# A change to a kernel

A Trainium2 kernel in Tile. Each change is traced through the code before it is run; then its result is given, and at the end why.

## The inputs

From the reference program:

~~~python
D_MODEL = 1024
BATCH = 1
SEQ = 1024
DEPTH = 1
D_INNER = 2 * D_MODEL
D_ATTN = D_INNER // 2
D_SSM = D_INNER - D_ATTN
SB_HEAD_DIM = 64
SB_HEADS = D_ATTN // SB_HEAD_DIM
SSM_HEAD_DIM = 64
SSM_HEADS = D_SSM // SSM_HEAD_DIM
SSM_GROUPS = 2
SSM_STATE = 128
CONV_WIDTH = 4
SSD_CHUNK = 128
Q_BLOCK = 128
NORM_EPS = 1e-6
D_XBC = D_SSM + 2 * SSM_GROUPS * SSM_STATE
D_PROJ = 4 * D_ATTN + D_XBC + SSM_HEADS + D_SSM
DT_MIN = 1e-3
DT_MAX = 1e-1
kernel_name = "hybrid_stickbreak_ssd_layer"
_drawn_inputs = setup_inputs
def setup_inputs(seed: int = 0) -> dict:
    key = jax.random.key(seed)
    ks = jax.random.split(key, 16)
    f = jnp.float32
    nrm = jax.random.normal
    x = nrm(ks[0], (BATCH, SEQ, D_MODEL), f)
    c = nrm(ks[1], (BATCH, D_MODEL), f)
    w_ada = nrm(ks[2], (DEPTH, D_MODEL, 3 * D_MODEL), f) * D_MODEL ** -0.5
    b_ada = 0.02 * nrm(ks[3], (DEPTH, 3 * D_MODEL), f)
    norm_in_gain = 1.0 + 0.1 * nrm(ks[4], (DEPTH, D_MODEL), f)
    w_in = nrm(ks[5], (DEPTH, D_MODEL, D_PROJ), f) * D_MODEL ** -0.5
    conv_w = nrm(ks[6], (DEPTH, CONV_WIDTH, D_XBC), f) * CONV_WIDTH ** -0.5
    conv_b = 0.02 * nrm(ks[7], (DEPTH, D_XBC), f)
    dt0 = jnp.exp(jax.random.uniform(ks[8], (DEPTH, SSM_HEADS), f, math.log(DT_MIN), math.log(DT_MAX)))
    dt_bias = dt0 + jnp.log(-jnp.expm1(-dt0))
    a_log = jnp.log(jax.random.uniform(ks[9], (DEPTH, SSM_HEADS), f, 1.0, 16.0))
    d_skip = 1.0 + 0.1 * nrm(ks[10], (DEPTH, SSM_HEADS), f)
    sb_norm_gain = 1.0 + 0.1 * nrm(ks[11], (DEPTH, D_ATTN), f)
    ssm_norm_gain = 1.0 + 0.1 * nrm(ks[12], (DEPTH, D_SSM), f)
    w_out = nrm(ks[13], (DEPTH, D_INNER, D_MODEL), f) * D_INNER ** -0.5
    norm_f_gain = 1.0 + 0.1 * nrm(ks[14], (D_MODEL,), f)
    return {"x": x, "c": c, "w_ada": w_ada, "b_ada": b_ada, "norm_in_gain": norm_in_gain,
            "w_in": w_in, "conv_w": conv_w, "conv_b": conv_b, "dt_bias": dt_bias,
            "a_log": a_log, "d_skip": d_skip, "sb_norm_gain": sb_norm_gain,
            "ssm_norm_gain": ssm_norm_gain, "w_out": w_out, "norm_f_gain": norm_f_gain}
def setup_inputs(seed=0):
    import zlib
    import numpy as np
    out = dict(_drawn_inputs(seed))
    spreads = {}
    factors = {'conv_b': 7.982, 'd_skip': 4.35}
    for name, (base, spread) in spreads.items():
        noise = np.random.default_rng([zlib.crc32(name.encode()), seed]).standard_normal(out[name].shape)
        drawn = base * np.exp(spread * noise) if base else spread * noise
        out[name] = jnp.asarray(drawn.astype(out[name].dtype))
    for name, factor in factors.items():
        out[name] = (out[name] * factor).astype(out[name].dtype)
    return out
~~~

## The kernel

This version passes the check below. Parts that the changes do not touch are left out, as marked.

~~~python
from contextlib import ExitStack, nullcontext
import concourse.bass as bass
import concourse.tile as tile
from concourse import mybir
from concourse.masks import make_identity
from concourse._compat import with_exitstack
F32 = mybir.dt.float32
F32R = mybir.dt.float32r
AF = mybir.ActivationFunctionType
ALU = mybir.AluOpType
AX = mybir.AxisListType
P = 128
S = 1024
D = 1024
KT = 8
TB = 8
HALF = 512
DP = 6672
EPS = 1e-6
C_Q, C_K, C_V, C_Z, C_XBC, C_DT, C_ZS = 0, 1024, 2048, 3072, 4096, 5632, 5648
@with_exitstack
def hybrid_layer_kernel(
# ... lines 23 to 40 left out
):
    nc = tc.nc
    pinned = [False]
    def K(ins):
        return tc.keep_in_program_order(ins) if pinned[0] else ins
    class Engine:
        def __init__(self, eng):
            self.eng = eng
        def __getattr__(self, name):
            op = getattr(self.eng, name)
            return lambda *args, **kw: K(op(*args, **kw))
    V, A, G, SP = Engine(nc.vector), Engine(nc.scalar), Engine(nc.gpsimd), Engine(nc.sync)
    T = nc.tensor
    cp = ctx.enter_context(tc.tile_pool(name="cp", bufs=1))
    hp = ctx.enter_context(tc.tile_pool(name="hp", bufs=1))
    wp = ctx.enter_context(tc.tile_pool(name="wp", bufs=2))
    sp = ctx.enter_context(tc.tile_pool(name="sp", bufs=2))
    dr = ctx.enter_context(tc.tile_pool(name="dr", bufs=1, space=bass.MemoryType.DRAM))
    pj = ctx.enter_context(tc.tile_pool(name="pj", bufs=2, space=bass.MemoryType.PSUM))
    pz = ctx.enter_context(tc.tile_pool(name="pz", bufs=4, space=bass.MemoryType.PSUM))
    pt = ctx.enter_context(tc.tile_pool(name="pt", bufs=1, space=bass.MemoryType.PSUM))
    pv = ctx.enter_context(tc.tile_pool(name="pv", bufs=1, space=bass.MemoryType.PSUM))
    uid = [0]
    def mk(pool, tag, shape, dtype=F32, bufs=None):
        uid[0] += 1
        kw = {} if bufs is None else {"bufs": bufs}
        return pool.tile(shape, dtype, tag=tag, name=f"{tag}_{uid[0]}", **kw)
    def const(name, shape, dtype=F32):
        return cp.tile(shape, dtype, tag=name, name=name)
    def big(dtype=F32):
        return mk(sp, "big", [P, S], dtype, bufs=8)
    def duo(dtype=F32):
        return mk(sp, "be", [P, 2, S], dtype, bufs=4)
    def bank(pool, tag):
        return mk(pool, tag, [P, HALF])
    rows = mk(sp, "cbm", [P, 2, P], bufs=2)[:, 0, :]
# ... lines 77 to 112 left out
    def late_consts():
        tmp4, dsk, dtb, alog = (late_at[n] for n in ("tmp4", "dsk", "dtb", "alog"))
        trigt = tmp4[:, 0, :]
        G.affine_select(out=trigt, in_=ones, compare_op=ALU.is_gt, fill=0.0, base=0,
                        pattern=[[-1, P]], channel_multiplier=1)
        dsk_rows = tmp4[0:8, 2, :]
        V.tensor_copy(dsk_rows.rearrange("k (e r) -> k e r", e=2),
                      dsk.unsqueeze(2).broadcast_to([8, 2, 64]))
        pr = bank(pv, "pv")
        K(T.transpose(pr[:, :76], tmp4[0:76, 1, :], ident[0:76, 0:76]))
        V.tensor_copy(cols[:, 32:108], pr[:, :76])
        pr = bank(pv, "pv")
        K(T.transpose(pr[:, :8], dsk_rows, ident[0:8, 0:8]))
        dcol = const("dcol", [P, 8])
# ... lines 127 to 133 left out
    def run(gen):
        for _ in gen:
            pass
    def chain(*gens):
        for g_ in gens:
            yield from g_
    def weave(*parts, until_first=False):
        live = [[g_, tot, 0.0] for g_, tot in parts]
        head = live[0]
        while live if not until_first else head in live:
            it = min(live, key=lambda z: z[2] / z[1])
            try:
                it[2] += next(it[0])
            except StopIteration:
                live.remove(it)
    h_hi, h_lo = [None] * KT, [None] * KT
    def wtile(dtype, tag):
        return mk(wp, tag, [P, 544], dtype, bufs={"raw": 2, "whi": 4, "wlo": 4}[tag])
    def split(raw, n, room=None):
        hi, lo = room or (wtile(F32R, "whi")[:, :n], wtile(F32R, "wlo")[:, :n])
        if pinned[0]:
            V.tensor_copy(hi, raw[:, :n])
        else:
            A.copy(hi, raw[:, :n])
        (V if pinned[0] else G).tensor_tensor(lo, raw[:, :n], hi.bitcast(F32), op=ALU.subtract)
        return hi, lo
    def load_f(col, tag="raw"):
        return [load_piece(("f", col, g), tag) for g in range(2)]
    def split_f(halves):
        return [split(raw, HALF) for raw in halves]
    pieces, ready, raws, asked = [], [], [], []
    at = {"split": 0, "wide": 0, "done": 0}
    row, stored = {}, set()
    def load_piece(piece, tag="raw"):
        kind, a, g = piece[0], piece[1], piece[2]
        raw = wtile(F32, tag)
        if kind == "f":
            src = w_in[0][g * HALF:(g + 1) * HALF, a:a + P].rearrange("(k p) f -> p k f", p=P)
            SP.dma_start(raw[:, :HALF].rearrange("p (k f) -> p k f", f=P), src)
        elif kind == "v":
            src = w_in[0][2 * g * P:2 * (g + 1) * P, C_V + a * 256:C_V + (a + 1) * 256]
            SP.dma_start(raw[:, :HALF].rearrange("p (k f) -> p k f", f=256),
                         src.rearrange("(k p) f -> p k f", p=P))
        elif kind == "g":
            SP.dma_start(raw[:, :HALF], w_ada[0][a * P:(a + 1) * P, 2048 + g * HALF:2048 + (g + 1) * HALF])
        elif kind == "b":
            SP.dma_start(raw[0:1, :HALF], b_ada[:, 2048 + g * HALF:2048 + (g + 1) * HALF])
        else:
# ... lines 182 to 185 left out
    def load_upto(n):
        while len(raws) < min(len(pieces), n):
            asked.append(clock[0])
            raws.append(load_piece(pieces[len(raws)]))
    def ahead(now=False):
        n = at["split"]
# ... lines 192 to 197 left out
        raw = raws[n]
        if kind in "gb":
            sl = slice(g * HALF, (g + 1) * HALF)
            if kind == "b":
                gate = row["sum"][0:1, sl]
                V.tensor_tensor(gate, gate, raw[0:1, :], op=ALU.add)
            elif a == 0:
                if g == 0:
                    row["sum"] = mk(sp, "sq", [P, S], bufs=2)
# ... lines 207 to 210 left out
        else:
            if at["wide"] - at["done"] == 5:
                return False
            room = [mk(sp, "st", [P, HALF], F32R, bufs=2) for _ in range(2)] if at["wide"] % 5 == 4 else None
            ready.append(split(raw, HALF, room))
            at["wide"] += 1
        at["split"] += 1
        after(2.0, lambda: load_upto(n + 3))
        return True
    def take(n):
        while len(ready) < n:
            assert ahead(True)
        got = ready[:n]
        del ready[:n]
        return got
    def used(n=1):
        at["done"] += n
    def mm_f(ps, wts, k, b):
        ws = slice(k % 4 * P, (k % 4 + 1) * P)
        whi, wlo = wts[k // 4]
        for n, (w, h) in enumerate(((whi, h_hi[k]), (whi, h_lo[k]), (wlo, h_hi[k]))):
            K(T.matmul(ps, w[:, ws], h[:, b * HALF:(b + 1) * HALF],
                       start=(k == 0 and n == 0), stop=(k == KT - 1 and n == 2)))
    def inproj_f(col, evac, between=None):
        wts = take(2) if pinned[0] else split_f(load_f(col))
        for b in range(2):
            ps = bank(pj, "pj")
            for k in range(KT):
                mm_f(ps, wts, k, b)
                if pinned[0]:
                    ahead()
                    if b and k % 4 == 3:
                        used()
                yield 0.7
            evac(b, ps)
            if between:
                yield between(b)
    def inproj_v(vc, with_dt, v_tiles, dt_raw, extra=None):
# ... lines 249 to 256 left out
                raw = wtile(F32, "raw")
# ... lines 258 to 266 left out
        for i in range(TB):
            ps = bank(pj, "pj")
            ts_ = slice(i * P, (i + 1) * P)
            for k in range(KT):
# ... lines 271 to 289 left out
    def v_alloc():
        return [mk(sp, "v", [P, S], bufs=3) for _ in range(2)]
# ... lines 292 to 299 left out
    def load_x(i):
        xt[i] = big()
        SP.dma_start(xt[i], x[0, i * P:(i + 1) * P, :])
    HOMES = (("hl", range(0, 4)), ("hl", range(4, 8)), ("bc", None), ("be", None))
    aws = {}
    def load_ada(c_):
        tag, at_ = HOMES[c_]
        tiles_ = []
        for n in range(4):
            if tag == "hl":
                t_ = hp.tile([P, S], F32, tag=f"hl{at_[n]}", name=f"aw{c_}_{n}")
            elif tag == "bc":
                t_ = mk(sp, "bc", [P, S], bufs=4)
            else:
                if n % 2 == 0:
                    both = duo()
                t_ = both[:, n % 2]
            t_ = t_.rearrange("p (k s f) -> p k s f", k=2, s=2)
            for e in range(2):
                SP.dma_start(t_[:, :, e, :],
                             w_ada[0][2 * n * P:2 * (n + 1) * P, e * D + c_ * 256:e * D + (c_ + 1) * 256]
                             .rearrange("(k p) f -> p k f", p=P))
            tiles_.append(t_)
        aws[c_] = tiles_
    w_raw, w_hi, w_lo = [None] * KT, [None] * KT, [None] * KT
    spare = []
    def load_w4(k):
        if k >= 6:
            w_raw[k] = wtile(F32, "raw")[:, :HALF]
        else:
            if k % 2 == 0:
                spare.append(mk(sp, "v", [P, 2, HALF], bufs=3))
            w_raw[k] = spare[-1][:, k % 2]
        SP.dma_start(w_raw[k], w_in[0][k * P:(k + 1) * P, C_XBC:C_XBC + HALF])
    w_far = {}
    def split_w4(k):
        if k < 4:
            w_hi[k], w_lo[k] = wtile(F32R, "whi")[:, :HALF], wtile(F32R, "wlo")[:, :HALF]
        else:
            if k == 4:
                w_far["lo"] = duo(F32R)
            if k % 2 == 0:
                w_far["hi"] = mk(sp, "sq", [P, 2, HALF], F32R, bufs=2)
            w_hi[k] = w_far["hi"][:, k % 2]
            w_lo[k] = w_far["lo"][:, k // 2 % 2, k % 2 * HALF:(k % 2 + 1) * HALF]
        A.copy(w_hi[k], w_raw[k])
    def split_lo(k):
        V.tensor_tensor(w_lo[k], w_raw[k], w_hi[k].bitcast(F32), op=ALU.subtract)
# ... lines 348 to 364 left out
    def norm_x(i):
        junk = mk(sp, "om", [P, 1028], bufs=2)
        A.activation(junk[:, :S], xt[i], AF.Square, accum_out=ssq[:, i:i + 1])
        A.activation(rstd[:, i:i + 1], ssq[:, i:i + 1], AF.Sqrt, scale=1.0 / D, bias=eps_t[:, 0:1])
        V.reciprocal(rstd[:, i:i + 1], rstd[:, i:i + 1])
        V.tensor_scalar_mul(xt[i], xt[i], rstd[:, i:i + 1])
    sums = mk(sp, "th", [P, 2, HALF], bufs=1)
    pas = {}
    def ada_mm(c_, n=0, last=True):
        if n == 0:
            pas[c_] = bank(pj, "pj")
        for q in range(4):
            K(T.matmul(pas[c_][32 * q:32 * q + 32, :], cact32[:, 4 * n + q, :],
                       aws[c_][2 * n + q // 2][:, q % 2].rearrange("p s f -> p (s f)"),
                       start=(n == 0), stop=last))
    def ada_sum(c_, kks=range(4, 8), join=True):
        acc_ = sums[:, c_ % 2]
        for kk in kks:
            aw_ = aws[c_][kk // 2][:, kk % 2].rearrange("p s f -> p (s f)")
            if kk == 4:
                V.tensor_scalar_mul(acc_, aw_, cact[:, kk:kk + 1])
            else:
                V.scalar_tensor_tensor(acc_, aw_, cact[:, kk:kk + 1], acc_, op0=ALU.mult, op1=ALU.add)
        if join:
            V.tensor_tensor(acc_, acc_, pas[c_], op=ALU.add)
    def ada_turn(c_):
        pa = bank(pj, "pj")
        for n in range(4):
            K(T.matmul(pa[:, n:n + 1], sums[:, c_ % 2, n * P:(n + 1) * P], ones[:, 0:1], start=True, stop=True))
        return pa
    def ada_add(c_, pa):
        k2 = slice(2 * c_, 2 * c_ + 2)
        V.tensor_tensor(shc[:, k2], pa[:, 0:2], cols[:, 8 + 2 * c_:10 + 2 * c_], op=ALU.add)
        V.tensor_tensor(gsc[:, k2], pa[:, 2:4], cols[:, 16 + 2 * c_:18 + 2 * c_], op=ALU.add)
        V.scalar_tensor_tensor(gsc[:, k2], gsc[:, k2], 1.0, cols[:, 24 + 2 * c_:26 + 2 * c_],
                               op0=ALU.add, op1=ALU.mult)
    hfs = duo()
    n_mod = [0]
    def turn_x(k, hb, ptt=None, qs=range(4)):
        if ptt is None:
            ptt = bank(pt, "pt") if n_mod[0] % 2 else bank(pv, "pv")
            n_mod[0] += 1
        for q in qs:
            K(T.transpose(ptt[:, q * P:(q + 1) * P], xt[hb * 4 + q][:, k * P:(k + 1) * P], ident))
        return ptt
    def modulate(k, hb, ptt=None, c0=0, c1=HALF, full_v=False):
        ptt = turn_x(k, hb) if ptt is None else ptt
        if hb == 0 and c0 == 0:
            h_hi[k] = hp.tile([P, S], F32R, tag=f"hh{k}", name=f"hh{k}")
            h_lo[k] = hp.tile([P, S], F32R, tag=f"hl{k}", name=f"hl{k}")
        sl = slice(hb * HALF + c0, hb * HALF + c1)
        n = 2 * hb + k % 2
        hf = hfs[:, n // 2, n % 2 * HALF + c0:n % 2 * HALF + c1]
        A.activation(h_hi[k][:, sl], ptt[:, c0:c1], AF.Identity, scale=gsc[:, k:k + 1], bias=shc[:, k:k + 1])
        if full_v:
            V.tensor_scalar(hf, ptt[:, c0:c1], gsc[:, k:k + 1], shc[:, k:k + 1], op0=ALU.mult, op1=ALU.add)
        else:
            A.activation(hf, ptt[:, c0:c1], AF.Identity, scale=gsc[:, k:k + 1], bias=shc[:, k:k + 1])
        V.tensor_tensor(h_lo[k][:, sl], hf, h_hi[k][:, sl].bitcast(F32), op=ALU.subtract)
    us = []
    def mm_h(k, hb, fs_=range(4), c0=0, c1=HALF):
        sl = slice(hb * HALF + c0, hb * HALF + c1)
        terms = ((w_hi[k], h_hi[k]), (w_lo[k], h_hi[k]), (w_hi[k], h_lo[k]))
        todo = [(f, n) for n in range(3) for f in fs_]
        if k == KT - 1 or (k, hb) == (0, 1):
            todo.sort()
        for f, n in todo:
            if k == 0 and n == 0 and c0 == 0:
                acc[f] = bank(pz, "pz")
            w, h = terms[n]
            K(T.matmul(acc[f][:, c0:c1], w[:, f * P:(f + 1) * P], h[:, sl],
                       start=(k == 0 and n == 0 and c0 == 0), stop=(k == KT - 1 and n == 2)))
            if k == KT - 1 and n == 2:
                if hb == 0:
                    us.append(conv_buf(f >= 2))
                conv_in(us[f], hb, acc[f])
    def conv_in(u, b, ps):
        A.copy(u[:, 3 + b * HALF:3 + (b + 1) * HALF], ps)
    def conv_buf(wide=False):
        u = duo().rearrange("p u s -> p (u s)") if wide else mk(sp, "om", [P, 1028], bufs=2)
        G.memset(u[:, 0:3], 0.0)
        return u
    acc = {}
    def fillers(n):
        pf = bank(pz, "pz")
        for _ in range(n):
            K(T.matmul(pf[:, :P], ident, ident, start=True, stop=True))
    fillers(6)
    norm_x(0)
    ada_mm(0, 0, False)
    pts = [bank(pv, "pv"), bank(pt, "pt")]
    def turn_pair(i):
        for k in range(2):
            turn_x(k, 0, pts[k], (i,))
# ... lines 459 to 528 left out
    def conv_post(j, u, dst):
        A.activation(dst, u[:, 3:3 + S], AF.Identity, scale=cw[:, 36 + j:37 + j], bias=cw[:, 48 + j:49 + j])
        for tap in range(2, -1, -1):
            V.scalar_tensor_tensor(dst, u[:, tap:tap + S], cw[:, 12 * tap + j:12 * tap + j + 1],
                                   dst, op0=ALU.mult, op1=ALU.add)
        th = mk(sp, "th", [P, S], bufs=1)
        A.activation(th, dst, AF.Tanh)
        V.scalar_tensor_tensor(dst, th, 1.0, dst, op0=ALU.add, op1=ALU.mult)
    def conv_tile(j, dst):
        box = []
        def evac(b, ps):
            if b == 0:
                box.append(conv_buf())
            conv_in(box[0], b, ps)
        yield from inproj_f(C_XBC + j * P, evac)
        conv_post(j, box[0], dst)
    u_d = dr.tile([KT, P, S], F32, tag="u_d", name="u_d")
    y_d = dr.tile([KT, P, S], F32, tag="y_d", name="y_d")
# ... lines 547 to 556 left out
    def xs_tiles(js):
        for j in js:
            xs[j] = big()
            yield from conv_tile(j, xs[j])
    def bc_tiles(g):
        Cg[g] = mk(sp, "bc", [P, S], bufs=4)
        yield from conv_tile(10 + g, Cg[g])
        Bg[g] = mk(sp, "bc", [P, S], bufs=4)
        yield from conv_tile(8 + g, Bg[g])
# ... lines 566 to 577 left out
    NT = 10
# ... lines 579 to 589 left out
    V.tensor_tensor(ld, dt_t, aneg.unsqueeze(1).broadcast_to([P, TB, 16]), op=ALU.mult)
    pr = bank(pt, "pt")
    K(T.matmul(pr[:, 0:P], tri, ldf, start=True, stop=True))
    K(T.matmul(pr[:, P:2 * P], trigt, ldf, start=True, stop=True))
# ... lines 594 to 599 left out
    acT_d = dr.tile([P, P], F32, tag="acT_d", name="acT_d")
    A.dma_start(acT_d, acT)
    run(bc_tiles(0))
    def ssd_group(g):
# ... lines 604 to 606 left out
        def load_abc(ch):
            am = duo().rearrange("p u (h t) -> p u h t", t=P)
            r0 = ch * 16 + 8 * g
            A.dma_start(am[:, 0], acT_d[r0:r0 + 8, :].unsqueeze(0).broadcast_to([P, 8, P]))
            return am
        ams = [load_abc(0), load_abc(1)]
        decay = None
        for ch in range(TB):
# ... lines 615 to 623 left out
            if ch < TB - 2:
                with tc.issue_after(decay.ins):
                    ams.append(load_abc(ch + 2))
            pc = bank(pt, "pt")
            K(T.matmul(pc[:, 0:P], Bt[:, ts_], Ct[:, ts_], start=True, stop=True))
            K(T.transpose(pc[:, P:2 * P], Bt[:, ts_], ident))
# ... lines 630 to 632 left out
            V.tensor_tensor(m, m, cbm[:, 0:1, :].broadcast_to([P, 8, P]), op=ALU.mult)
            px = bank(pz, "pz")
            for j in range(4):
                K(T.transpose(px[:, j * P:(j + 1) * P], xs[4 * g + j][:, ts_], ident))
            xd = mk(sp, "sq" if ch % 2 else "v", [P, 2, 8, 64], bufs=2 if ch % 2 else 3)
            V.tensor_tensor(xd[:, 0], px.rearrange("p (h r) -> p h r", r=64),
                            dt_t[:, ch, hs].unsqueeze(2).broadcast_to([P, 8, 64]), op=ALU.mult)
            py = bank(pz, "pz")
            cd = mk(sp, "cdy", [P, 8], bufs=2)
            V.tensor_copy(cd, abc[:, :, P - 1])
# ... lines 643 to 658 left out
            if ch < TB - 1:
                G.tensor_tensor(xd[:, 1], xd[:, 0],
                                dte[:, ch, hs].unsqueeze(2).broadcast_to([P, 8, 64]), op=ALU.mult)
                pst = bank(pv, "pv")
                K(T.matmul(pst, cbm[:, 1, :], xd[:, 1].rearrange("p h r -> p (h r)"), start=True, stop=True))
                nst = mk(sp, "st", [P, 8, 64], bufs=2)
# ... lines 665 to 672 left out
    def gate_ssm(j):
        box = []
        def evac(b, ps):
            if b == 0:
                box.append(mk(sp, "th", [P, S], bufs=1))
            th, sl = box[0], slice(b * HALF, (b + 1) * HALF)
            A.activation(th[:, sl], ps, AF.Tanh, scale=0.5)
            V.scalar_tensor_tensor(th[:, sl], th[:, sl], 1.0, ps, op0=ALU.add, op1=ALU.mult)
            V.tensor_tensor(xs[j][:, sl], xs[j][:, sl], th[:, sl], op=ALU.mult)
        yield from inproj_f(C_ZS + j * P, evac)
        if pinned[0]:
            after(4.0, lambda: gated(j))
        else:
            gated(j)
    def gated(j):
        if not pinned[0]:
            if j == 0:
                A.activation(sq_s, xs[j], AF.Square)
            else:
                sq = mk(sp, "om", [P, 1028], bufs=2)[:, :S]
                A.activation(sq, xs[j], AF.Square)
                G.tensor_tensor(sq_s, sq_s, sq, op=ALU.add)
# ... lines 695 to 698 left out
        def square(sl):
            A.activation(sq[:, sl], xs[j][:, sl], AF.Square)
            V.tensor_tensor(sq_s[:, sl], sq_s[:, sl], sq[:, sl], op=ALU.add)
        def gain(sl):
            A.activation(xs[j][:, sl], xs[j][:, sl], AF.Copy, scale=cols[:, 100 + j:101 + j])
        for b in range(2):
            sl = slice(b * HALF, (b + 1) * HALF)
            after(1.5 * b, lambda sl=sl: square(sl))
            after(3.0 + 1.5 * b, lambda sl=sl: gain(sl))
        after(6.0, lambda: SP.dma_start(u_d[j], xs[j]))
    def row_rstd(sq, eps_i, name):
        pr_ = bank(pt, "pt")
        for i in range(TB):
            K(T.matmul(pr_[:, i:i + 1], sq[:, i * P:(i + 1) * P], ones[:, 0:1], start=True, stop=True))
        r = const(name, [P, TB])
        A.copy(r, pr_[:, 0:TB])
        A.activation(r, r, AF.Sqrt, scale=1.0 / D, bias=eps_t[:, eps_i:eps_i + 1])
        V.reciprocal(r, r)
        return r
    clock = [0.0]
    events, late = [], {"A": [], "V": []}
    credit = {"A": 0.0, "V": 0.0}
    RATE = {"A": 1.1, "V": 0.8}
    def after(delay, fn):
        events.append((clock[0] + delay, fn))
    def pop(q):
        _, fn = late[q].pop(0)
        fn()
    def tick(us):
        clock[0] += us
        for q in "AV":
            credit[q] = credit[q] + us * RATE[q] if late[q] else 0.0
            while late[q] and credit[q] >= 0.0:
                credit[q] -= late[q][0][0]
                pop(q)
        for ev in sorted((e for e in events if e[0] <= clock[0]), key=lambda e: e[0]):
            events.remove(ev)
            ev[1]()
    def flush(q, upto):
        while not upto():
            pop(q)
            credit[q] = min(credit[q], 0.0)
    sq_a_box = []
    def qk(p, box):
        parts = []
        def evac(b, ps):
            if b == 0:
                parts.extend((big(F32R), big(F32R)))
            hi, lo = parts[-2:]
            sl = slice(b * HALF, (b + 1) * HALF)
            A.copy(hi[:, sl], ps)
            if pinned[0]:
                full = mk(sp, "th", [P, S], bufs=1)[:, sl]
                A.copy(full, ps)
                V.tensor_tensor(lo[:, sl], full, hi[:, sl].bitcast(F32), op=ALU.subtract)
            else:
                V.tensor_tensor(lo[:, sl], ps, hi[:, sl].bitcast(F32), op=ALU.subtract)
        for base in (C_Q, C_K):
            yield from inproj_f(base + p * P, evac, gate_row if p == 7 and base == C_Q else None)
        box[p] = parts
    zgs = {}
    def zgate_evac(p):
        def evac(b, ps):
            if b == 0:
                zgs[p] = mk(sp, "bc", [P, S], bufs=4)
            zg = zgs[p][:, b * HALF:(b + 1) * HALF]
            A.activation(zg, ps, AF.Sigmoid)
            V.scalar_tensor_tensor(zg, zg, cols[:, 92 + p:93 + p], ps, op0=ALU.mult, op1=ALU.mult)
        return evac
    def zgate(p):
        yield from inproj_f(C_Z + p * P, zgate_evac(p))
    GROUPS = {7: ((7, 0, 512), (7, 512, 512)), 6: ((6, 0, 512), (6, 512, 384)),
              5: ((5, 0, 384), (5, 384, 384)), 4: ((4, 0, 384), (4, 384, 256)),
              3: ((3, 0, 512), (2, 0, 384)), 1: ((1, 0, 256), (0, 0, 128))}
    ROUND = (("v", 2, -1), ("s", 7, 0), ("t", 1, -1), ("t", 0, -1), ("s", 6, 0), ("v", 0, -1), ("s", 5, 0),
             ("t", 7, 0), ("s", 4, 0), ("t", 6, 0), ("v", 6, 0), ("s", 3, 0), ("t", 5, 0), ("t", 4, 0),
             ("v", 4, 0), ("s", 1, 0), ("t", 3, 0), ("t", 2, 0))
    tiles, pav = {}, {}
    seq = {"made": 0, "scanned": [], "weights": set()}
    def scores(p, g):
        qh, ql, kh, kl = box[p]
        flush("A", lambda: not late["A"])
        n_ = seq["made"]
        flush("V", lambda: len(seq["scanned"]) >= n_ - 1)
        seq["made"] += 1
        for i in {i for i, _, _ in GROUPS[g]}:
            if i % 2 == 1:
                tiles[p, i // 2] = [duo(), duo()]
        oms = [mk(sp, "om", [P, 1028], bufs=2), mk(sp, "bc", [P, S], bufs=4)]
        parts = []
        for i, c0, cw_ in GROUPS[g]:
            zs = [bank(pz, "pz") for _ in range(2)]
            mw = max(cw_, 256)
            for n, (a, k_) in enumerate(((qh, kh), (qh, kl), (ql, kh))):
                for e in range(2):
                    r = slice(64 * e, 64 * e + 64)
                    K(T.matmul(zs[e][:, :mw], a[r, i * P:(i + 1) * P], k_[r, c0:c0 + mw],
                               start=(n == 0), stop=(n == 2)))
            parts.append((i, c0, cw_, zs))
        off = {}
        for i, _, _, _ in parts:
            off.setdefault(i, 0 if i == g else 512)
        def sigmoids(i, c0, cw_, z, e):
            W = (i + 1) * P
            last = c0 + cw_ == W
            be, om = tiles[p, i // 2][e][:, i % 2], oms[e][:, off[i] + c0:off[i] + c0 + cw_]
            A.activation(om, z[:, :cw_], AF.Sigmoid, scale=-0.125)
            A.activation(be[:, c0:c0 + cw_ - last], z[:, :cw_ - last], AF.Sigmoid, scale=0.125)
            if last:
                late["V"].append((0.75 + 1.9e-3 * (W - P), lambda: scan(i, e)))
                late["V"].append((0.25 + 0.95e-3 * W, lambda: weights(i, e)))
        def scan(i, e):
            W = (i + 1) * P
            om = oms[e][:, off[i]:off[i] + W]
            diag, rest = om[:, W - P:W][:, ::-1], om[:, 0:W - P][:, ::-1]
            V.tensor_tensor_scan(diag, diag, ident[:, ::-1], 0.0, op0=ALU.mult, op1=ALU.max)
            if i:
                V.tensor_tensor_scan(rest, rest, rest, om[:, W - P:W - P + 1],
                                     op0=ALU.mult, op1=ALU.bypass)
        def weights(i, e):
            W = (i + 1) * P
            be, om = tiles[p, i // 2][e][:, i % 2], oms[e][:, off[i]:off[i] + W]
            V.memset(be[:, W - 1:W], 0.0)
            V.tensor_tensor(be[:, :W - 1], be[:, :W - 1], om[:, 1:W], op=ALU.mult)
            seq["weights"].add((p, i, e))
            if e == 1 and i == parts[-1][0]:
                seq["scanned"].append((p, g))
        for e in range(2):
            for i, c0, cw_, zs in parts:
                cost = 0.3 + 1.6e-3 * cw_
                late["A"].append((cost, lambda i=i, c0=c0, cw_=cw_, z=zs[e], e=e: sigmoids(i, c0, cw_, z, e)))
        tick(1.8)
    def turned(p, i):
        for e in range(2):
            if (p, i, e) not in seq["weights"]:
                flush("A", lambda: (p, i, e) in seq["weights"] or not late["A"])
                flush("V", lambda: (p, i, e) in seq["weights"])
            be = tiles[p, i // 2][e][:, i % 2]
            for j0 in range(0, i + 1, 4):
                j1 = min(i + 1, j0 + 4)
                ptt = bank(pt, "pt")
                for j in range(j0, j1):
                    K(T.transpose(ptt[:, (j - j0) * P:(j - j0 + 1) * P], be[:, j * P:(j + 1) * P], ident))
                A.copy(be[:, j0 * P:j1 * P], ptt[:, :(j1 - j0) * P])
                tick(0.11 * (j1 - j0))
                fill(0.5 + 0.1 * (j1 - j0), True)
    def values(p, i0):
        tl, hb, q0 = tiles.pop((p, i0 // 2)), i0 // 4, i0 % 4
        if q0 == 2:
            pav[p] = bank(pv, "pv")
        for j in range(i0 + 2):
            u = int(j > i0)
            for e in range(2):
                K(T.matmul(pav[p][64 * e:64 * e + 64, (q0 + u) * P:(q0 + 2) * P],
                           vs[p][:, j * P + 64 * e:j * P + 64 * e + 64],
                           tl[e][:, u:2, j * P:(j + 1) * P], start=(j == 0), stop=(j > i0)))
        if q0 == 2:
            return
        sl = slice(hb * HALF, (hb + 1) * HALF)
        if p == 0 and hb == 1:
            sq_a_box.append(mk(sp, "sq", [P, S], bufs=2))
        sq_a = sq_a_box[0]
        if p == 0:
            A.activation(sq_a[:, sl], pav[p], AF.Square)
        else:
            sq = mk(sp, "th", [P, S], bufs=1)
            A.activation(sq[:, sl], pav[p], AF.Square)
            V.tensor_tensor(sq_a[:, sl], sq_a[:, sl], sq[:, sl], op=ALU.add)
        V.tensor_tensor(zgs[p][:, sl], pav[p], zgs[p][:, sl], op=ALU.mult)
        if hb == 0:
            after(3.0, lambda: (SP.dma_start(y_d[p], zgs[p]), stored.add(p)))
        tick(0.2 * i0 + 0.4)
    def gate_row(b):
        gate = row["sum"][:, b * HALF:(b + 1) * HALF]
        pg = bank(pj, "pj")
        K(T.matmul(pg, ones, gate, start=True, stop=True))
        A.copy(gate, pg)
        return 1.1
    def outproj(w_h, w_l, evac, first=None):
        yt = take(2)
        for b in range(2):
            ps = first if first is not None and b == 0 else bank(pj, "pj")
            sl = slice(b * HALF, (b + 1) * HALF)
            for k in range(KT):
                yh, yl = yt[k // 4]
                ks = slice(k % 4 * P, (k % 4 + 1) * P)
                for n, (y, w) in enumerate(((yh, w_h), (yh, w_l), (yl, w_h))):
                    K(T.matmul(ps, y[:, ks], w(k, b), start=(k == 0 and n == 0), stop=(k == KT - 1 and n == 2)))
                ahead()
                if b and k % 4 == 3:
                    used()
                yield 0.7
            evac(sl, ps)
    t2_d = dr.tile([TB, P, D], F32, tag="t2_d", name="t2_d")
    wo_h, wo_l = [None] * KT, {}
    wa_h, wa_l = [None] * KT, [None] * KT
    hooks = {}
    def turn():
        wts = take(2)
        pss = [bank(pj, "pj") for _ in range(2)]
        RATE["V"] = 0.35
        raw = {}
        def load_half(g, tile_):
            for q in range(4):
                t = tile_(q)
                for u in range(2):
                    raw[2 * q + u, g] = t[:, u]
                    r0 = 1024 + (2 * q + u) * P
                    SP.dma_start(t[:, u], w_out[0][r0:r0 + P, g * HALF:(g + 1) * HALF])
        def split_w(k, g, lo_eng):
            hi = wo_h[k][:, g * HALF:(g + 1) * HALF]
            if k % 2 == 0:
                n = k // 2 + (0 if g else 4)
                wo_l[k // 2, g] = hp.tile([P, 2, HALF], F32R, tag=f"hl{n}", name=f"wol{k}_{g}")
            lo = wo_l[k // 2, g][:, k % 2]
            A.copy(hi, raw[k, g])
            lo_eng.tensor_tensor(lo, raw[k, g], hi.bitcast(F32), op=ALU.subtract)
        def split_late(k):
            if wo_h[k] is None:
                after(0.9, lambda: split_late(k))
            else:
                split_w(k, 1, V)
        def second():
            load_half(1, lambda q: mk(sp, "big", [P, 2, HALF], bufs=8))
            for k in range(KT):
                after(3.5 + 0.8 * k, lambda k=k: split_late(k))
        hooks["second"] = second
        for g, b in ((0, 0), (1, 0), (0, 1), (1, 1)):
# ... lines 927 to 932 left out
            if (g, b) == (0, 1):
                load_half(0, lambda q: hp.tile([P, 2, HALF], F32, tag=f"hl{q}", name=f"wor{q}"))
        for k, b in [(k, b) for k in range(6) for b in range(2)] + [(6, 0), (7, 0), (6, 1), (7, 1)]:
# ... lines 936 to 939 left out
            if b:
                wo_h[k] = hp.tile([P, S], F32R, tag=f"hh{k}", name=f"woh{k}")
# ... lines 942 to 948 left out
    def split_wout(raw, hi, lo):
        for g in range(2):
            sl = slice(g * HALF, (g + 1) * HALF)
            A.copy(hi[:, sl], raw[:, sl])
            V.tensor_tensor(lo[:, sl], raw[:, sl], hi[:, sl].bitcast(F32), op=ALU.subtract)
    def out_ssm():
        x_at = {}
        def load_x2(i):
            x_at[i] = big() if i < 2 else mk(sp, "v", [P, S], bufs=3)
            SP.dma_start(x_at[i], x[0, i * P:(i + 1) * P, :])
        for i in range(TB):
            t3 = []
            def evac(sl, ps):
                if not t3:
                    t3.append(mk(sp, "v", [P, S], bufs=3))
                V.scalar_tensor_tensor(t3[0][:, sl], ps, rstds["s"][:, i:i + 1], row["sum"][:, sl],
                                       op0=ALU.mult, op1=ALU.mult)
            yield from outproj(lambda k, b: wo_h[k][:, b * HALF:(b + 1) * HALF],
                               lambda k, b: wo_l[k // 2, b][:, k % 2], evac, None if i else bank(pz, "pz"))
            if not x_at:
                load_x2(i)
            t2 = x_at.pop(i)
            V.tensor_tensor(t2, t2, t3[0], op=ALU.add)
            after(6.0, lambda t2=t2, i=i: SP.dma_start(t2_d[i], t2))
            if i + 1 < TB:
                after(8.0, lambda i=i: load_x2(i + 1))
    box, vs = {}, {0: v_cur[0], 1: v_cur[1]}
    rstds = {}
    def v_next(p):
        tl = v_alloc()
        vs[p], vs[p + 1] = tl
        yield from inproj_v(p // 2, False, tl, None, rows_s if p == 2 else None)
    def rows_s(cols_, k):
        if k < KT:
            K(T.matmul(cols_[:, k:k + 1], sq_s[:, k * P:(k + 1) * P], ones[:, 0:1], start=False, stop=False))
            return
        r = rstds["s"] = const("r_s", [P, TB])
        A.copy(r, cols_)
        A.activation(r, r, AF.Sqrt, scale=1.0 / D, bias=eps_t[:, 1:2])
        V.reciprocal(r, r)
    SIDES = (("z0", "g4", "g5", "g6", "g7", "q1"), ("z1", "q2", "v2"), ("z2", "q3", "z3"), ("q4", "v4"),
             ("z4", "q5", "z5"), ("q6", "v6"), ("z6", "q7", "t7"), ("o",))
    COST = {"z": 11.2, "g": 11.2, "q": 22.4, "v": 22.4, "t": 11.3, "o": 36.0}
    gates = [("g", k, g) for k in range(KT) for g in range(2)] + [("b", 0, 0), ("b", 0, 1)]
    gens, totals = [], []
    for p, side in enumerate(SIDES):
        todo = []
        for job in side:
            what, n = job[0], int(job[1:] or 0)
            todo.append({"z": lambda n=n: zgate(n), "g": lambda n=n: gate_ssm(n), "q": lambda n=n: qk(n, box),
                         "v": lambda n=n: v_next(n), "t": turn,
                         "o": out_ssm}[what])
            starts = {"z": [C_Z + n * P], "t": [C_Z + n * P], "g": [C_ZS + n * P],
                      "q": [C_Q + n * P, C_K + n * P]}.get(what, [])
            for col in starts:
                pieces += [("f", col, g) for g in range(2)]
                if 2 <= p <= 5:
                    pieces += gates[:1 + (what == "z")]
                    del gates[:1 + (what == "z")]
            if what == "v":
                pieces += [("v", n // 2, g) for g in range(4)]
        if p == 5:
            pieces += gates
        gens.append(todo)
        totals.append(sum(COST[job[0]] for job in side))
    pieces += [("y", i, g, u_d) for i in range(TB) for g in range(2)]
    pieces += [("y", i, g, y_d) for i in range(TB) for g in range(2)]
    beside = chain(bc_tiles(1), xs_tiles(range(4, 8)))
    for _ in range(KT + 1):
        next(beside)
    weave((ssd_group(0), 27.0), (beside, 56.0))
    weave((ssd_group(1), 27.0), (chain(*[gate_ssm(j) for j in range(4)], qk(0, box)), 63.0))
    load_upto(2)
    ahead(True), ahead(True)
    pinned[0] = True
    def side_all():
        for p, todo in enumerate(gens):
            for job in todo:
                for cost in job():
                    yield p, cost / totals[p], cost
    side = side_all()
    done, upto = [0.0], [0.1]
    def side_step():
        p, share, cost = next(side)
        done[0] = max(done[0], p) + share
        tick(cost)
    def count(what, i):
        if what == "s":
            return 4.0
        if what == "v":
            return 0.0
        return 2 * sum(0.5 + 0.1 * (min(i + 1, j0 + 4) - j0) for j0 in range(0, i + 1, 4))
    PER_PAIR = sum(count(what, i) for what, i, _ in ROUND)
    raw_a = [None] * KT
    def load_a(k, raw):
        raw_a[k] = raw
        SP.dma_start(raw, w_out[0][k * P:(k + 1) * P, :])
    def split_a(k, lo):
        wa_l[k] = lo()
        split_wout(raw_a[k], wa_h[k], wa_l[k])
    def front():
        for k in range(4):
            load_a(k, big())
            wa_h[k] = big(F32R)
            after(6.0 + 2.0 * k, lambda k=k: split_a(k, lambda: big(F32R) if k else
                                                     mk(sp, "bc", [P, S], F32R, bufs=4)))
    def back(k):
        raw, hi = duo(), duo(F32R)
        wa_h[k], wa_h[k + 1] = hi[:, 0], hi[:, 1]
        lo = []
        def place(n):
            if k == 4:
                return mk(sp, "bc", [P, S], F32R, bufs=4) if n else big(F32R)
            if not lo:
                lo.append(duo(F32R))
            return lo[0][:, n]
        for n in range(2):
            after(2.0, lambda n=n: load_a(k + n, raw[:, n]))
            after(8.0 + 2.0 * n, lambda n=n: split_a(k + n, lambda: place(n)))
    def fill(share, least=False):
        upto[0] += share / PER_PAIR
        if least and done[0] >= upto[0] and done[0] % 1.0 < 0.93:
            side_step()
        while done[0] < upto[0]:
            side_step()
    for p in range(9):
        for what, i, before in ROUND:
            if not 0 <= p + before < 8:
                continue
            if what == "v":
                values(p + before, i)
            elif what == "t":
                turned(p + before, i)
            else:
                while p not in box:
                    side_step()
                scores(p, i)
                fill(4.0)
            if (p, what, i) == (6, "s", 1):
                while "second" not in hooks:
                    side_step()
                hooks["second"]()
                while done[0] < 7.0 + 5.7 / totals[7]:
                    side_step()
                upto[0] = done[0]
            if (p, what, i) == (7, "s", 1):
                front()
            if p == 8 and what == "v":
                back(4 if i else 6)
    def more(us):
        left = us
        for _, _, cost in side:
            tick(cost)
            left -= cost
            if left <= 0:
                return
    more(8.0)
    r_a = row_rstd(sq_a_box[0], 0, "r_a")
    gf_b = mk(sp, "v", [P, S], bufs=3)
    after(4.0, lambda: SP.dma_start(gf_b, norm_f_gain.unsqueeze(0).broadcast_to([P, D])))
    more(1e9)
    fs = const("fs", [P, TB])
    def load_t2(i):
        t2 = mk(sp, "om", [P, 1028], bufs=2)[:, :S]
        SP.dma_start(t2, t2_d[i])
        return t2
    def run_ticking(gen):
        for cost in gen:
            tick(cost)
    t2s = {0: load_t2(0)}
    for i in range(TB):
        t2 = t2s[i]
        r = mk(sp, "v", [P, S], bufs=3)
        sq = mk(sp, "th", [P, S], bufs=1)
        fi = fs[:, i:i + 1]
        if i < TB - 1:
            t2s[i + 1] = load_t2(i + 1)
            def evac(sl, ps):
                V.scalar_tensor_tensor(r[:, sl], ps, r_a[:, i:i + 1], row["sum"][:, sl],
                                       op0=ALU.mult, op1=ALU.mult)
                V.tensor_tensor(r[:, sl], r[:, sl], t2[:, sl], op=ALU.add)
            run_ticking(outproj(lambda k, b: wa_h[k][:, b * HALF:(b + 1) * HALF],
                                lambda k, b: wa_l[k][:, b * HALF:(b + 1) * HALF], evac))
            def finish(r=r, sq=sq, fi=fi, i=i):
                V.reciprocal(fi, fi)
                V.scalar_tensor_tensor(r, r, fi, gf_b, op0=ALU.mult, op1=ALU.mult)
                after(3.0, lambda: SP.dma_start(out[0, i * P:(i + 1) * P, :], r))
            A.activation(sq, r, AF.Square, accum_out=fi)
            A.activation(fi, fi, AF.Sqrt, scale=1.0 / D, bias=eps_t[:, 0:1])
            after(3.0, finish)
            continue
        part = const("part", [P, 3])
        yt = take(2)
        cuts = ((0, 512), (512, 768), (768, 1024))
        for n, (c0, c1) in enumerate(cuts):
            ps = bank(pj, "pj")
            for k in range(KT):
                yh, yl = yt[k // 4]
                ks = slice(k % 4 * P, (k % 4 + 1) * P)
                for m, (y, w) in enumerate(((yh, wa_h[k]), (yh, wa_l[k]), (yl, wa_h[k]))):
                    K(T.matmul(ps[:, :c1 - c0], y[:, ks], w[:, c0:c1],
                               start=(k == 0 and m == 0), stop=(k == KT - 1 and m == 2)))
                tick(0.7)
            sl = slice(c0, c1)
            V.scalar_tensor_tensor(r[:, sl], ps[:, :c1 - c0], r_a[:, i:i + 1], row["sum"][:, sl],
                                   op0=ALU.mult, op1=ALU.mult)
            V.tensor_tensor(r[:, sl], r[:, sl], t2[:, sl], op=ALU.add)
# ... lines 1156 to 1171 left out
_INS = ["x", "c", "w_ada", "b_ada", "norm_in_gain", "w_in", "conv_w", "conv_b", "dt_bias", "a_log",
        "d_skip", "sb_norm_gain", "ssm_norm_gain", "w_out", "norm_f_gain"]
_OUTS = [((1, S, D), "float32")]
def kernel(**inputs):
# ... lines 1176 to 1182 left out
    for name in _INS:
        a = _np.ascontiguousarray(inputs[name])
        arrays[f"in_{name}_dram"] = a
        args.append(nc.dram_tensor(f"in_{name}_dram", a.shape, _mybir.dt.from_np(a.dtype), kind="ExternalInput").ap())
    for i, (shape, dtype) in enumerate(_OUTS):
        dt = _mybir.dt.from_np(_np.dtype(dtype))
        args.append(nc.dram_tensor(f"out_{i}_dram", shape, dt, kind="ExternalOutput").ap())
# ... lines 1190 to 1195 left out
~~~

## The check

Each version is built for the chip and then run in the instruction-level simulator with its race detector on. The run must end, and the outputs must be finite and agree with the reference within bounds. A version can fail by a data race, a semaphore race, a deadlock, NaN or inf, wrong values, a read of memory that it has not written, or a refusal by the build. The simulator fills memory that was never written with NaN and refuses most reads of bytes that still belong to an earlier tile. Tile gives a tile its slot at its first write; tiles of one tag take their slots in the order in which the code first writes them, while other ready work may be reordered; a deadlock over slots is found when the kernel is built.

## Change 1, to the kernel above

~~~diff
--- before.py
+++ after.py
@@ -767,12 +767,15 @@
         return evac
     def zgate(p):
         yield from inproj_f(C_Z + p * P, zgate_evac(p))
-    GROUPS = {7: ((7, 0, 512), (7, 512, 512)), 6: ((6, 0, 512), (6, 512, 384)),
-              5: ((5, 0, 384), (5, 384, 384)), 4: ((4, 0, 384), (4, 384, 256)),
-              3: ((3, 0, 512), (2, 0, 384)), 1: ((1, 0, 256), (0, 0, 128))}
-    ROUND = (("v", 2, -1), ("s", 7, 0), ("t", 1, -1), ("t", 0, -1), ("s", 6, 0), ("v", 0, -1), ("s", 5, 0),
-             ("t", 7, 0), ("s", 4, 0), ("t", 6, 0), ("v", 6, 0), ("s", 3, 0), ("t", 5, 0), ("t", 4, 0),
-             ("v", 4, 0), ("s", 1, 0), ("t", 3, 0), ("t", 2, 0))
+    GROUPS = {7: ((7, 0, 512, 0, 0), (7, 512, 512, 1, 0)), 6: ((6, 0, 512, 0, 0), (6, 512, 384, 1, 0)),
+              5: ((5, 0, 512, 0, 0), (5, 512, 256, 1, 0), (1, 0, 256, 1, 256)),
+              4: ((4, 0, 384, 0, 0), (4, 384, 256, 1, 0), (0, 0, 128, 1, 256)),
+              3: ((3, 0, 512, 0, 0), (2, 0, 384, 1, 0))}
+    ROUND = (("s", 7, 0), ("t", 3, -1), ("t", 2, -1), ("v", 2, -1), ("s", 6, 0), ("t", 7, 0),
+             ("s", 5, 0), ("t", 6, 0), ("v", 6, 0), ("s", 4, 0), ("t", 5, 0), ("t", 1, 0),
+             ("s", 3, 0), ("t", 4, 0), ("v", 4, 0), ("f", 0, 0), ("t", 0, 0), ("v", 0, 0))
+    def place(p, i):
+        return (tiles[p, i // 2], 0) if i > 1 else (tiles[p, 2], 6 * P)
     tiles, pav = {}, {}
     seq = {"made": 0, "scanned": [], "weights": set()}
     def scores(p, g):
@@ -781,27 +784,25 @@
         n_ = seq["made"]
         flush("V", lambda: len(seq["scanned"]) >= n_ - 1)
         seq["made"] += 1
-        for i in {i for i, _, _ in GROUPS[g]}:
-            if i % 2 == 1:
-                tiles[p, i // 2] = [duo(), duo()]
+        if g % 2:
+            tiles[p, g // 2] = [duo(), duo()]
         oms = [mk(sp, "om", [P, 1028], bufs=2), mk(sp, "bc", [P, S], bufs=4)]
         parts = []
-        for i, c0, cw_ in GROUPS[g]:
-            zs = [bank(pz, "pz") for _ in range(2)]
+        zs = [[bank(pz, "pz") for _ in range(2)] for _ in range(2)]
+        for i, c0, cw_, b, z0 in GROUPS[g]:
             mw = max(cw_, 256)
             for n, (a, k_) in enumerate(((qh, kh), (qh, kl), (ql, kh))):
                 for e in range(2):
                     r = slice(64 * e, 64 * e + 64)
-                    K(T.matmul(zs[e][:, :mw], a[r, i * P:(i + 1) * P], k_[r, c0:c0 + mw],
+                    K(T.matmul(zs[b][e][:, z0:z0 + mw], a[r, i * P:(i + 1) * P], k_[r, c0:c0 + mw],
                                start=(n == 0), stop=(n == 2)))
-            parts.append((i, c0, cw_, zs))
-        off = {}
-        for i, _, _, _ in parts:
-            off.setdefault(i, 0 if i == g else 512)
+            parts.append((i, c0, cw_, [z[:, z0:z0 + cw_] for z in zs[b]]))
+        off = {i: 0 if i == g else (g + 1) * P for i, _, _, _ in parts}
         def sigmoids(i, c0, cw_, z, e):
             W = (i + 1) * P
             last = c0 + cw_ == W
-            be, om = tiles[p, i // 2][e][:, i % 2], oms[e][:, off[i] + c0:off[i] + c0 + cw_]
+            tl, x0 = place(p, i)
+            be, om = tl[e][:, i % 2, x0:x0 + W], oms[e][:, off[i] + c0:off[i] + c0 + cw_]
             A.activation(om, z[:, :cw_], AF.Sigmoid, scale=-0.125)
             A.activation(be[:, c0:c0 + cw_ - last], z[:, :cw_ - last], AF.Sigmoid, scale=0.125)
             if last:
@@ -817,7 +818,8 @@
                                      op0=ALU.mult, op1=ALU.bypass)
         def weights(i, e):
             W = (i + 1) * P
-            be, om = tiles[p, i // 2][e][:, i % 2], oms[e][:, off[i]:off[i] + W]
+            tl, x0 = place(p, i)
+            be, om = tl[e][:, i % 2, x0:x0 + W], oms[e][:, off[i]:off[i] + W]
             V.memset(be[:, W - 1:W], 0.0)
             V.tensor_tensor(be[:, :W - 1], be[:, :W - 1], om[:, 1:W], op=ALU.mult)
             seq["weights"].add((p, i, e))
@@ -833,7 +835,8 @@
             if (p, i, e) not in seq["weights"]:
                 flush("A", lambda: (p, i, e) in seq["weights"] or not late["A"])
                 flush("V", lambda: (p, i, e) in seq["weights"])
-            be = tiles[p, i // 2][e][:, i % 2]
+            tl, x0 = place(p, i)
+            be = tl[e][:, i % 2, x0:x0 + (i + 1) * P]
             for j0 in range(0, i + 1, 4):
                 j1 = min(i + 1, j0 + 4)
                 ptt = bank(pt, "pt")
@@ -843,16 +846,17 @@
                 tick(0.11 * (j1 - j0))
                 fill(0.5 + 0.1 * (j1 - j0), True)
     def values(p, i0):
-        tl, hb, q0 = tiles.pop((p, i0 // 2)), i0 // 4, i0 % 4
-        if q0 == 2:
+        (tl, x0), hb, q0 = place(p, i0), i0 // 4, i0 % 4
+        if i0 in (6, 0):
             pav[p] = bank(pv, "pv")
         for j in range(i0 + 2):
             u = int(j > i0)
             for e in range(2):
                 K(T.matmul(pav[p][64 * e:64 * e + 64, (q0 + u) * P:(q0 + 2) * P],
                            vs[p][:, j * P + 64 * e:j * P + 64 * e + 64],
-                           tl[e][:, u:2, j * P:(j + 1) * P], start=(j == 0), stop=(j > i0)))
-        if q0 == 2:
+                           tl[e][:, u:2, x0 + j * P:x0 + (j + 1) * P], start=(j == 0), stop=(j > i0)))
+        tick(0.2 * i0 + 0.4)
+        if i0 in (6, 0):
             return
         sl = slice(hb * HALF, (hb + 1) * HALF)
         if p == 0 and hb == 1:
@@ -867,7 +871,6 @@
         V.tensor_tensor(zgs[p][:, sl], pav[p], zgs[p][:, sl], op=ALU.mult)
         if hb == 0:
             after(3.0, lambda: (SP.dma_start(y_d[p], zgs[p]), stored.add(p)))
-        tick(0.2 * i0 + 0.4)
     def gate_row(b):
         gate = row["sum"][:, b * HALF:(b + 1) * HALF]
         pg = bank(pj, "pj")
@@ -1035,7 +1038,7 @@
     def count(what, i):
         if what == "s":
             return 4.0
-        if what == "v":
+        if what in "vf":
             return 0.0
         return 2 * sum(0.5 + 0.1 * (min(i + 1, j0 + 4) - j0) for j0 in range(0, i + 1, 4))
     PER_PAIR = sum(count(what, i) for what, i, _ in ROUND)
@@ -1079,22 +1082,27 @@
                 values(p + before, i)
             elif what == "t":
                 turned(p + before, i)
+            elif what == "f":
+                fill(4.0)
             else:
                 while p not in box:
                     side_step()
                 scores(p, i)
-                fill(4.0)
-            if (p, what, i) == (6, "s", 1):
+                if i != 3:
+                    fill(4.0)
+            if (p, what, i) == (6, "f", 0):
                 while "second" not in hooks:
                     side_step()
                 hooks["second"]()
                 while done[0] < 7.0 + 5.7 / totals[7]:
                     side_step()
                 upto[0] = done[0]
-            if (p, what, i) == (7, "s", 1):
+            if (p, what, i) == (7, "f", 0):
                 front()
+            if (p, what, i) == (7, "v", 0):
+                back(4)
             if p == 8 and what == "v":
-                back(4 if i else 6)
+                back(6)
     def more(us):
         left = us
         for _, _, cost in side:
~~~

### Trace

1. The hunks in order.
 - `GROUPS` entries gain a bank index and a bank column. Rows 1 and 0 join groups 5 and 4, and group 1 goes. `ROUND` is reordered with a new "f" item, and `place` puts rows 0 and 1 into `tiles[p, 2]` at column 768.
 - `scores`: pairs of `duo()` (tag "be") are made when `g % 2`. Four "pz" banks per group are allotted up front, and `off` becomes `(g + 1) * P`.
 - `sigmoids`, `weights`, `turned`: rows are addressed through `place`.
 - `values`: no pop; the "pv" bank opens at i0 6 and 0; `tick(0.2 * i0 + 0.4)` moves ahead of the return.
 - `count`: "f" counts 0.
 - Main loop: the fill after s3 becomes "f". `second` and `front` hang on "f", `back(4)` on (7, "v", 0), `back(6)` on round 8's v.

2. Do rows 0 and 1 overlap rows 4 and 5? Row 5 ends at 6·128 = 768; row 1 takes 768..1024 at u = 1, row 0 takes 768..896 at u = 0. `values(p, 0)`: j = 0 reads `0:2` at 768..896, j = 1 reads u = 1 at 896..1024. All of these are written and turned by t1 and t0 beforehand. There is no overlap.

3. Do two groups in one PSUM bank break each other? In group 5, bank 1 gets row 5 in columns 0..256 and then row 1 in 256..512 with its own start. The Trainium skill says the first flag clears written-bits over the bank, not data. Row 5's group has had its last matmul by then, and matmuls complete in program order, so its sums stay. Group 4 has `mw = 256` for row 0, columns 256..512, which fits. Six score terms per part are unaffected.

4. Widths of `om`: group 5 needs 768 + 256 = 1024 and the "bc" tile is exactly 1024; group 4 needs 640 + 128; group 3 needs 512 + 384. `seq["scanned"]` waits for the last part at e = 1, listed last in the queue. These fit.

5. "be" has 4 slots, two per pair. s7 takes (p,3) while (p-1,1) lives, after v0 has ended (p-1,2). s5 comes after v2 ended (p-1,1); s3 comes after v6 ended (p,3). Never more than four. `back(4)` after v0 of pair 7 has the two slots of (7,2) free. `back(6)` follows v2 of pair 7. Its `lo` duo follows the release of a `back(4)` raw. This holds.

6. "pv" has one slot: v6, v4 finish the upper half, then v0 opens a bank, and v2 in the next round finishes it. No printed user comes between them. `inproj_v` and `ahead` are partly left out and are not guessed at.

7. Side work: new PER_PAIR is 5·4 + 19.2 = 39.2; round 0 lacks t3 and t2 (3.4), so round p starts at p + 0.1 − 0.087 = p + 0.013. Side p−1 has then finished. `vs[p]` is ready before v6.

8. Next, `front` and `back` and tag "big" (8 slots). Does the new time of `back(4)` preserve the order of its allocations with those of `front`? `front` at time F runs four `load_a(k, big())`, whose DMA writes at once: 4 slots. `wa_h[k] = big(F32R)` is first written in split k, at F + 6 + 2k, that is F+6, F+8, F+10, F+12. Split 0 puts `lo` in "bc"; splits 1 to 3 use `big(F32R)`. Each split k gives raw k back only after its last `V.tensor_tensor(lo..., raw...)`.

9. Occupancy from `front` alone: 4 raws. Split 0: hi0 makes 5, raw0 leaves 4. Split 1: hi1, lo1 make 6, leaves 5. Split 2: 7, leaves 6. Split 3: 8, leaves 7. Then row 4 of `back(4)`, `place(0)` = `big(F32R)`, makes 8. It fits exactly, provided that row 4 comes after split 3.

10. When does row 4 come? `after(8.0 + 2.0 * n, ...)` with n = 0, counted from the call of `back(4)`. The call must be at least 4 after F to come after F+12. Between `front()` at (7, "f", 0) and `back(4)` at (7, "v", 0) stand `turned(7, 0)` and `values(7, 0)`.
 - `turned(7, 0)`: for each e, `tick(0.11)` and `fill(0.6, True)`. The fill raises `upto` by 0.6/39.2 = 0.0153. A side step in "o" is 0.7/36 = 0.0194. If `done >= upto`, `least` gives one step; otherwise the shortfall is below 0.0194 and one step closes it. `done` is near 8.16, so its fraction is below 0.93. Two steps in all: 2·0.7 + 2·0.11 = 1.62.
 - `values(7, 0)`: `tick(0.4)`, then return.
 So the call is at about F + 2.02. `flush` does not advance the clock.

11. Row 4's split is therefore due at F + 10.02: after split 2 (F+10) and before split 3 (F+12). `tick` sorts due events by time, so even one tick holding both keeps this order. The margin is almost 2, larger than any step.

12. The count again: after split 2, raw3, hi0, hi1, hi2, lo1, lo2 = 6. Row 4's lo makes 7. Split 3: hi3 takes the eighth; `V.tensor_tensor(lo[:, sl], raw[:, sl], ...)` needs a ninth for lo3. Could one be freed? raw3 is released only after that very instruction and its second half. hi0..2, lo1, lo2 and row 4's lo are read by the last loop's `outproj`, which follows. None can be freed. The lo3 write waits on a slot that only its own completion, or work behind it, frees.

13. Is the earlier order consistent with this count? Formerly `back(4)` followed t3 and t2 of pair 7: ticks 2·0.44 + 2·0.33 = 1.54, with a fill of 3.4/43.2 = 0.079, at least four steps of 0.7, about 4.3 or more. That put row 4 after F+12, so eight sufficed. The count agrees with the passing code. The two big tiles of `load_x2` (i < 2) are used in the first two of the output tiles; at F roughly three and a half have gone by. If one still lived, the shortage would only grow.

14. Could "bc" save it? No: `place(0)` for k = 4 takes `big`, while only n = 1 takes "bc". The choice is fixed in the code.

15. Weighing: the row packing, banks, "be" slots and widths all hold. The moved `back(4)` lets row 4's lo take a "big" slot ahead of split 3, and that needs nine of eight. It follows from fixed clock values in the code, so it does not depend on a schedule. Forecast: a deadlock over slots, found when the kernel is built.

Verdict before the run: it deadlocks (chance of passing: 7 in 100).

### Result

The version deadlocked.

~~~text
DeadlockException: Deadlock detected!
Tile big_1363_9187 (needed by I-9189, InstTensorTensor from kernel.py::51) is waiting for a slot of tag 'big' of pool 'sp' (bufs=8); all of that tag's slots are held by big_1333_9049, big_1335_9052, big_1337_9055, big_1338_9056, big_1339_9058, big_1359_9152, big_1361_9170, big_1362_9175.
Tile pj_1374_9261 (needed by I-9262, InstMatmult from kernel.py::889) is waiting for a slot of tag 'pj' of pool 'pj' (bufs=2); all of that tag's slots are held by pj_1356_9141, pj_1366_9202.
If the tiles on a line above must be live at the same time, raise bufs= for their tag or give some of them another tag.
  line 1198, in kernel: with _tile.TileContext(nc, schedule_with_timeline_sim=True) as tc:
~~~

## Trying a fix

Steps 9 to 12 found this fault: `big_1363_9187` is lo3, and the eight holders are hi0 to hi3, raw3, lo1, lo2 and row 4's lo, `big_1362_9175`. The repair can put split 4 after split 3 and keep split 5 before split 6.

~~~diff
--- before.py
+++ after.py
@@ -1068,5 +1068,5 @@
         for n in range(2):
             after(2.0, lambda n=n: load_a(k + n, raw[:, n]))
-            after(8.0 + 2.0 * n, lambda n=n: split_a(k + n, lambda: place(n)))
+            after(12.0 + 2.0 * n, lambda n=n: split_a(k + n, lambda: place(n)))
     def fill(share, least=False):
         upto[0] += share / PER_PAIR
~~~

Split 4 moves from about F + 10 to F + 14, behind split 3 at F + 12, so raw3 frees the slot for row 4's lo. `back(6)` shifts by the same 4.0, so split 6 stays behind split 5 and raw 4's "be" slot is free for the last duo. Some 47 units of side work remain after F, so every `wa_l` is set before the last loop. What remains is a fault of change 1 that the deadlock hid, likely in left-out lines. Chance of passing: 80 in 100.

The patched version passed the check.

The run confirms that the later split cures the slot deadlock; the patched version was not run on a chip. It gives up 4.0 of lead for the splits of rows 4 to 7; the loads stay. "keep split 5 before split 6" is one safe order only: splits 6 and 7 both ahead of split 4 also fit four "be" slots, since split 7 frees raw 6 before hi 4 is written.

## Why change 1 failed

The deciding rule is that a tile takes its slot at its first write, in code order; it comes from the statement of the check. `after` makes that order depend on due times. Before change 1, `turned` of rows 3 and 2 stood between `front()` and `back(4)`: at least 2.8 + 1.54 = 4.34, so row 4's split came at F+12.34 or later, behind split 3. The "pj" line is likely a consequence. The patch moves row 4's split to F+14.02, behind split 3 at F+12, so the fault is cured for the check.

On a chip. The build stops while the instructions are being ordered, so no program exists and nothing reaches a chip.

The trace in hindsight. The cause was reached; steps 9 to 12 decided it, and the recount holds: PER_PAIR 20 + 19.2 = 39.2; 0.6/39.2 = 0.0153 against 0.7/36 = 0.0194, hence one step per fill; 1.62 + 0.4 = 2.02. The message shows no `load_x2` tile among the holders, which settles the doubt left in step 13. The row packing, the shared score banks and the "be" pairs that `scores` makes (steps 2 to 6) are unchanged in the patched version. The "be" tiles of both `back` calls are touched: their splits come 4.0 later while their loads keep their times. Step 6 left `inproj_v` and `ahead` unjudged; the finding did not rest on them. Step 7's "round p starts at" p + 0.013 is false for p = 7: after (6, "f", 0) the main loop sets `upto[0] = done[0]`, at least 7.158, so round 7 starts at about 7.19. Its conclusion about the side work stands, and step 10's 8.16 agrees with the reset.

To carry over. When a call that schedules delayed work moves, recompute the due times of its first writes against other delayed work on the same tag, and count the slots in that new order, including the tile whose release needs the waiting instruction.
